# A change to a kernel

A Trainium2 kernel in raw Bass. Each change is traced through the code before it is run; then its result is given, and at the end why.

## The inputs

From the reference program:

~~~python
D_MODEL = 2048
BATCH = 1
SEQ = 256
DEPTH = 2
CHUNK = 64
N_MIXERS = 2
Q_BLOCK = 128
MLA_HEADS = 16
QK_NOPE = 128
QK_ROPE = 64
V_HEAD = 128
Q_LORA = 512
KV_LORA = 512
ROPE_THETA = 10000.0
MLA_QK = QK_NOPE + QK_ROPE
MLA_WIDTH = MLA_HEADS * V_HEAD
MLA_IN = Q_LORA + KV_LORA + QK_ROPE + MLA_WIDTH
ML_HEADS = 8
ML_QK = 128
ML_V = 256
ML_QK_WIDTH = ML_HEADS * ML_QK
ML_WIDTH = ML_HEADS * ML_V
CONV_W = 4
ML_IN = 2 * ML_QK_WIDTH + 2 * ML_WIDTH + 2 * ML_HEADS + ML_WIDTH
ALPHA = (2 * DEPTH) ** 0.25
BETA = (8 * DEPTH) ** -0.25
EPS = 1e-6
DEPTH_2 = 1
HEAD_DIM = 128
N_HEADS_A = D_MODEL // 256
N_KV_A = max(1, N_HEADS_A // 4)
N_HEADS_B = D_MODEL // 256
GRID_W = 64
NA_ROWS = 8
NA_COLS = 16
ROPE_AXIS_DIM = HEAD_DIM // 2
D_FF = -(-(8 * D_MODEL) // (3 * 256)) * 256
NORM_EPS = 1e-6
D_IN = sum(IN_SPLITS)
_drawn_inputs = setup_inputs
def setup_inputs(seed=0):
    out = dict(first_inputs(seed))
    for name, value in second_inputs(seed + 1).items():
        if name != "x":
            out[name + "_2"] = value
    return out
def setup_inputs(seed=0):
    import zlib
    import numpy as np
    out = dict(_drawn_inputs(seed))
    spreads = {}
    factors = {'mla_q_norm': 8.0,
     'mla_kv_norm': 8.0,
     'ml_conv_b': 8.0,
     'ml_head_norm': 8.0,
     'b_ada_2': 3.21,
     'norm1_w_2': 8.0,
     'q_norm_w_2': 8.0,
     'k_norm_w_2': 8.0,
     'nat_rpb_2': 8.0,
     'norm2_w_2': 3.644}
    for name, (base, spread) in spreads.items():
        noise = np.random.default_rng([zlib.crc32(name.encode()), seed]).standard_normal(out[name].shape)
        drawn = base * np.exp(spread * noise) if base else spread * noise
        out[name] = __import__('jax').numpy.asarray(drawn.astype(out[name].dtype))
    for name, factor in factors.items():
        out[name] = (out[name] * factor).astype(out[name].dtype)
    return out
~~~

## The kernel

This version passes the check below. Parts that the changes do not touch are left out, as marked.

~~~python
from contextlib import ExitStack
import concourse.bass as bass
from concourse import mybir
import numpy as np
ALU = mybir.AluOpType
ACT = mybir.ActivationFunctionType
AX_X = mybir.AxisListType.X
F32 = mybir.dt.float32
F32R = mybir.dt.float32r
I32 = mybir.dt.int32
P = 128
SEQ = 256
TOK = SEQ // P
D = 2048
KD = D // P
COLS = 1024
HALF = 512
RING = 4
# ... lines 19 to 53 left out
B_LO = B_VOZ + 96
B_QA = B_LO + 32
# ... lines 56 to 58 left out
B_VB = B_KB + 16
B_MERGE = B_VB + 16
B_WO = B_MERGE + 96
B_FFN = B_WO + 32
B_DOWN = B_FFN + 16 * FFN_PASSES
TURN_PLAN = (
    "c:dve kr@0:act krt@0:act krT@0:act z1@1:act cT@0:split8 qr@1:act qn0@0:act qn1@1:act qrT@0:dve kn0@1:dve "
# ... lines 66 to 73 stand in the diff
LAST_IN_GROUP = {}
FREED = {}
# ... lines 76 to 87 left out
    FREED[_name] = (_kind, _total[_kind])
# ... lines 89 to 99 left out
BANKS_BEFORE = {_name: 4 * _n for _n, _name in enumerate(
    ("cT", "x1Ta", "x1Tb", "yTa", "yTb", "hTa", "hTb", "mTa", "mTb", "h2Ta", "h2Tb"))}
TURN_COUNT = {}
for _name in GROUP:
# ... lines 104 to 111 stand in the diff
CASTS = {}
for _slot in range(48):
# ... lines 114 to 136 left out
def two_block_kernel(nc, positions, x, xT, pack, const, gate_b, qk_norm, rpbT, mla_w_in, mla_w_qb, mla_w_kvb,
# ... lines 138 to 141 left out
    with ExitStack() as ctx:
        def at(name, kb, shape, dt=F32):
            return nc.alloc_sbuf_tensor_at(name, shape, dt, offset=BASE + int(kb * K))
# ... lines 145 to 149 left out
        XH = at("XH", 48, [P, KD, SEQ], F32R)
        XL = at("XL", 64, [P, KD, SEQ], F32R)
        X = at("X", 80, [P, TOK, D])
        ada_raw = at("ada_raw", 96, [P, RING, HALF])
        acc_g = at("acc_g", 104, [P, D])
        acc_s = at("acc_s", 112, [P, 2, D])
# ... lines 156 to 183 left out
        oz = at("oz", 176.5, [P, TOK, D])
        z_tmp = at("z_tmp", 136, [P, TOK, COLS])
        decay = at("decay", 192.5, [P, 2, 384])
        select = at("select", 195.5, [8, ML_H, P])
        h_norm = at("h_norm", 160, [P, TOK, D])
        qa_tok = at("qa_tok", 128, [P, TOK, N_A, HD])
        yaL = at("yaL", 128, [P, N_A, SEQ], F32R)
        g_row = at("g_row", 136, [P, D])
        qaT = at("qaT", 144, [P, N_A, SEQ])
        yaH = at("yaH", 144, [P, N_A, SEQ], F32R)
        qbT = at("qbT", 152, [P, N_A, SEQ])
        ybH = at("ybH", 152, [P, N_A, SEQ], F32R)
        kbT = at("kbT", 160, [P, N_A, SEQ])
        ybL = at("ybL", 160, [P, N_A, SEQ], F32R)
        vb_tok = at("vb_tok", 168, [P, TOK, N_A * HD])
        sig_a = [at("sig_a0", 104, [P, TOK, COLS]), at("sig_a1", 168, [P, TOK, COLS])]
        sig_b = [at("sig_b0", 176, [P, TOK, COLS]), at("sig_b1", 184, [P, TOK, COLS])]
        kva_tok = at("kva_tok", 176, [P, TOK, 4, HD])
        kaT = at("kaT", 180, [P, N_KV, SEQ])
        na_bias = at("na_bias", 182, [P, GRID_W, N_A, REL_R])
        prob2 = at("prob2", 194, [P, 3, SEQ])
        probT2 = at("probT2", 197, [P, 2, SEQ])
        merged = sig_a
# ... lines 207 to 212 left out
        tmp = at("tmp", 200, [P, COLS])
        ident = at("ident", 204, [P, P])
        ones = at("ones", 204.5, [P, P])
        pk = at("pk", 205, [P, N_PACK])
        c_act = at("c_act", 206, [P, 16])
        mods = at("mods", 206.0625, [P, 2, 16])
        A_col = at("A_col", 206.1875, [P, 16])
        st = at("st", 206.25, [P, TOK, 4, 6])
        mvar = at("mvar", 206.4375, [P, TOK, 2])
        ss = at("ss", 206.46875, [P, 32])
# ... lines 223 to 260 left out
        ps = ctx.enter_context(nc.psum_tensor("ps", [P, 8 * HALF], F32))
        w_landed = [sem(f"w_landed{i}") for i in range(RING)]
        hi_ready, lo_ready = sem("hi_ready"), sem("lo_ready")
        block_done = sem("block_done")
# ... lines 265 to 269 left out
        freed_sem = {"act": sem("act_freed"), "dve": sem("dve_freed"), "split": tile_split, "taps": taps_done,
                     "product": product_done}
        ada_landed = [sem(f"ada_landed{i}") for i in range(RING)]
        ada_used = sem("ada_used")
# ... lines 274 to 277 left out
        def ev(name):
            if name not in events:
                events[name] = sem("e_" + name)
            return events[name]
# ... lines 282 to 299 left out
        def complete(name):
            if name in BANKS_BEFORE:
                return tiles_turned, BANKS_BEFORE[name] + 4
            return (block_done, LAST_BLOCK[name]) if name in LAST_BLOCK else (turn_done, TURN_COUNT[name])
        def grp(name):
            return GROUP[name] * 4 * HALF
# ... lines 306 to 310 left out
        def landed(n, j):
            two = max(0, min(n + 1, B_DOWN) - B_FFN)
            two = (two + RING - 1 - j) // RING if two > 0 else 0
# ... lines 314 to 324 stand in the diff
        x_starts = (0, 2, 4, 8, 12, KD)
        X_PARTS = len(x_starts) - 1
        def x_part(q):
            return slice(x_starts[q], x_starts[q + 1])
# ... lines 329 to 332 left out
        def _(sp):
# ... lines 334 to 390 left out
            def blocks(n0, nb, w, c0, beside):
# ... lines 392 to 449 left out
            with sp.Fori(0, FFN_PASSES) as q:
                with sp.Fori(0, KD // RING) as g:
                    for j in range(RING):
                        for part, mat in enumerate((w_gate[0], w_up[0])):
                            sp.wait_ge(lo_ready, 16 * q + (RING * g + (B_FFN + j - RING + 1)))
# ... lines 455 to 463 left out
            for c in range(2):
                for q in range(c, 2):
                    cols_ = slice(q * COLS + c * HALF, q * COLS + (c + 1) * HALF)
                    sp.wait_ge(ev(f"result{q}"), 2 + c - q)
                    sp.dma_start(out[0, P:2 * P, cols_], X[:, 1, cols_]).then_inc(ev("stored"), 16)
            sp.wait_ge(ev("stored"), 96)
        @block.gpsimd
        def _(pool):
            def load(name, dst, src):
                pool.dma_start(dst, src).then_inc(ev(name), 16)
            def cst(name, p0=0, p1=P):
                o, n = CONST[name]
# ... lines 476 to 488 stand in the diff
                    with pool.Fori(1, KD // RING) as g:
                        four(0, g, True)
                    u0 = 1
                with pool.Fori(u0, u1) as u:
                    with pool.Fori(0, KD // RING) as g:
                        four(u, g, True)
            def init_acc(acc, b0, n, zeroed):
                for o in range(0, n, HALF):
                    nc.gpsimd.memset(acc[:, o:o + HALF], 0.0).then_inc(acc_zero, 1)
                pool.wait_ge(acc_zero, zeroed)
                pool.dma_start(acc[0:1, :], b_ada[0:1, b0:b0 + n]).then_inc(bias_landed, 16)
# ... lines 500 to 512 left out
            nc.gpsimd.memset(small_raw[:, :, :], 0.0).then_inc(ev("small_zero"), 1)
            pool.wait_ge(ev("small_zero"), 1)
# ... lines 515 to 521 stand in the diff
            load("select", select[:, :, :].rearrange(flat), cst("select", 0, 8))
            row = N_A * REL_R
            for half in range(2):
                load("padded", padded[half, PAD_ROWS:PAD_ROWS + REL_C, :].rearrange("j (h i) -> j h i", h=N_A),
                     rpbT[:, :, 5 - half:5 - half + REL_R])
# ... lines 527 to 543 stand in the diff
            pool.wait_ge(*complete("ffn10"))
            load("final_row", *bcast(final_row[:, :], final_w))
        @block.scalar
        def _(act):
            own = [0]
            def link(ins):
                own[0] += 1
                ins.then_inc(s_act, 1)
                act.wait_ge(s_act, own[0])
            def hi_block(n, j, count):
                act.wait_ge(w_landed[j], count)
                if not isinstance(n, int) or n >= RING:
                    act.wait_ge(block_done, n - RING + 1)
                nc.scalar.copy(hi[:, j, :], raw[:, j, :]).then_inc(hi_ready, 1)
# ... lines 558 to 565 left out
            def rest(n0, nb, g0=1):
                c0 = landed(n0, 0)
                with act.Fori(g0, nb // RING) as g:
                    for j in range(RING):
                        hi_block(RING * g + (n0 + j), j, 16 * g + c0)
            def rest_blocks(n0, b0, b1, before=lambda b: None):
                for b in range(b0, b1):
                    before(b)
                    hi_block(n0 + b, b % RING, landed(n0 + b, b % RING))
            def turn(name):
                act.wait_ge(*complete(name))
                return grp(name)
            def bank_turned(name, n):
                act.wait_ge(tiles_turned, BANKS_BEFORE[name] + n + 1)
            def each_tok(name, dst, func=None, scale=1.0, width=COLS, src=lambda ap: ap, first=None):
# ... lines 581 to 590 left out
                ins.then_inc(freed_sem["act"], 1)
            def whole(name, dst, scale=1.0, width=4 * HALF):
                g = turn(name)
# ... lines 594 to 604 stand in the diff
                        act.wait_ge(tile_split, SPLIT_BASE[names[0]] + kk // 2)
                    ins = nc.scalar.activation(tmp[:, (kk % 4) * SEQ:(kk % 4 + 1) * SEQ],
                                               ps[:, g + k * SEQ:g + (k + 1) * SEQ], ACT.Identity,
                                               scale=gain(kk), bias=shift(kk))
                    if kk % 2 or kk == 0:
                        ins.then_inc(ev(event), 1)
            def half_squares(q, event, scratch, toks=range(TOK)):
                for tok in toks:
                    act.wait_ge(ev(event), 2 * q + tok + 1)
                    nc.scalar.activation(scratch(tok, q), X[:, tok, q * COLS:(q + 1) * COLS], ACT.Square,
                                         accum_out=ss[:, 2 * q + tok:2 * q + tok + 1]).then_inc(ev("x_squares"), 1)
            def rms_tile(n, squares):
                act.wait_ge(ev("x_squares"), squares)
                act.wait_ge(ev("rms"), n)
                for q in range(2):
                    c = slice(q * COLS, (q + 1) * COLS)
                    nc.scalar.mul(h_norm[:, 0, c], X[:, 0, c], ry[:, 0:1]).then_inc(ev("h_norm0"), 1)
            def x_hi(q):
                act.wait_ge(ev(f"xT{q}"), 16)
                nc.scalar.copy(XH[:, x_part(q), :], xT_raw[:, x_part(q), :]).then_inc(ev("x_hi"), 1)
# ... lines 625 to 627 left out
            nc.scalar.copy(hi[:, 0, 0:HALF], raw[:, 0, 0:HALF]).then_inc(ev("hi0_half"), 1)
            act.wait_ge(w_landed[0], 16)
            nc.scalar.copy(hi[:, 0, HALF:COLS], raw[:, 0, HALF:COLS]).then_inc(hi_ready, 1)
# ... lines 631 to 634 left out
            def inputs_before(b):
                if b % RING == 0:
                    x_hi(b // RING + 1)
                if b == 15:
                    act.wait_ge(ev("small1"), 16)
                    nc.scalar.copy(small_parts[:, :, 0, :], small_raw[:, :, :]).then_inc(ev("small_hi"), 1)
# ... lines 641 to 648 left out
            for i in range(4):
                if i >= 2:
                    act.wait_ge(ev("c_squares"), i - 1)
                nc.scalar.activation(tmp[:, (i % 2) * HALF:(i % 2 + 1) * HALF], ps[:, g + i * HALF:g + (i + 1) * HALF],
                                     ACT.Square, accum_out=ss[:, i:i + 1]).then_inc(ev("c_squares"), 1)
            def key_rope_before(b):
                if b == 9:
                    act.wait_ge(*complete("kr"))
                    nc.scalar.copy(krf[:, :], ps[:, grp("kr"):grp("kr") + SEQ]).then_inc(freed_sem["act"], 1)
# ... lines 658 to 664 left out
            ins.then_inc(freed_sem["act"], 1)
# ... lines 666 to 740 left out
            nc.scalar.copy(mods[:, 0, :], columns("ada1a", 0)).then_inc(freed_sem["act"], 1)
# ... lines 742 to 786 left out
            def heads_before(b):
# ... lines 788 to 791 left out
                if b >= 9 and (b - 9) % 4 == 0:
                    h = (b - 9) // 4
                    for tok in range(TOK):
# ... lines 795 to 798 left out
                        nc.scalar.activation(tmp[:, (u % 4) * ML_V:(u % 4 + 1) * ML_V], h_tok[:, h, tok, :], ACT.Square,
                                             accum_out=ss[:, u:u + 1]).then_inc(M2["sq"], 1)
# ... lines 801 to 817 left out
            for q in range(2):
                act.wait_ge(ev("row_made"), q + 1)
                cols_ = slice(q * COLS, (q + 1) * COLS)
                nc.scalar.activation(h_norm[:, 0, cols_], ps[:, row0_at(q):row0_at(q) + COLS], ACT.Square,
                                     accum_out=ss[:, 2 * q:2 * q + 1]) \
                  .then_inc(ev("x_squares" if q else "first_squares"), 1)
                nc.scalar.copy(X[:, 0, cols_], ps[:, row0_at(q):row0_at(q) + COLS]).then_inc(ev("row_copied"), 1)
            for q in range(2):
                cols_ = slice(q * COLS, (q + 1) * COLS)
                act.wait_ge(ev("x2_rows"), 1 + q)
                nc.scalar.activation(h_norm[:, 1, cols_], X[:, 1, cols_], ACT.Square,
                                     accum_out=ss[:, 1 + 2 * q:2 + 2 * q]) \
                  .then_inc(ev("x_squares" if q else "first_squares"), 1)
            act.wait_ge(ev("row_copied"), 2)
            rms_tile(1, 1)
            act.wait_ge(ev("rms"), 2)
# ... lines 834 to 840 stand in the diff
            first4(B_KVA)
            each_tok("qa", lambda t: qa_tok[:, t].rearrange(flat))
            rest(B_KVA, 8)
# ... lines 844 to 847 left out
            whole("qb", qbT[:, :, :].rearrange(flat), HD_SCALE)
            rest(B_KB, 16)
# ... lines 850 to 857 stand in the diff
                    whole("kaT", kaT[:, :, :].rearrange(flat), width=2 * SEQ)
            rest_blocks(B_VB, 4, 16, turned_before)
            first3(B_MERGE)
            each_tok("vb", lambda t: vb_tok[:, t, :])
            fourth(B_MERGE)
            def blk_step(i):
                if i < 32:
# ... lines 865 to 868 left out
                    nc.scalar.activation(prob2[:, i % 3, :], ps[:, o:o + SEQ], ACT.Exp, bias=nmax2[:, i:i + 1],
                                         accum_out=rsum2[:, i:i + 1]).then_inc(A3["exped"], 1)
# ... lines 871 to 877 left out
                if i >= 4 and i % 2 == 0:
# ... lines 879 to 881 left out
                    nc.scalar.copy(H[:, hh, :], ps[:, value_slot:value_slot + SEQ]).then_inc(A3["hi"], 1)
            def gate_half(name, tok, dst):
# ... lines 884 to 886 left out
                else:
                    act.wait_ge(*complete(name))
                    nc.scalar.activation(dst[:, 1, :], T(name, 1), ACT.Sigmoid).then_inc(freed_sem["act"], 1)
            for slot in range(48):
# ... lines 891 to 894 left out
                if slot in (14, 16):
                    gate_half("ga0", (slot - 14) // 2, sig_a[0])
                if slot in (30, 32):
                    act.wait_ge(A3["summed"], N_A)
# ... lines 899 to 905 stand in the diff
            for n in range(3):
                first4(B_MERGE + 72 + 8 * n)
                rest(B_MERGE + 72 + 8 * n, 8)
# ... lines 909 to 923 left out
            rest(B_WO + 16, 16)
            scratch = lambda t, q: h_norm[:, t, q * COLS:(q + 1) * COLS]
            half_squares(1, "x3", scratch, (0,))
# ... lines 927 to 936 stand in the diff
                nc.scalar.activation(tmp[:, :].rearrange("p (t n) -> p t n", t=TOK), gate_up(g)[:, :, 0, :],
                                     ACT.Silu).then_inc(ev("ffn_silu"), 1)
# ... lines 939 to 963 left out
            for tok in range(TOK):
                if tok == 0:
                    half_squares(1, "x4", lambda t, q: xsq[:, 2 * t + q, :], (tok,))
                else:
                    for c in range(2):
                        act.wait_ge(ev("x4"), 4 + c)
                        nc.scalar.activation(xsq[:, 3, c * HALF:(c + 1) * HALF],
                                             X[:, 1, COLS + c * HALF:COLS + (c + 1) * HALF], ACT.Square,
                                             accum_out=ss[:, 3 * (c + 1):3 * (c + 1) + 1]).then_inc(ev("x_squares"), 1)
                    act.wait_ge(ev("last_weighted"), 1)
                    nc.scalar.mul(X[:, 0, COLS:], last_x[:, :], ry[:, 0:1]).then_inc(ev("result2"), 1)
                act.wait_ge(ev("rms"), 5 + tok)
                for c in range(tok + 1):
                    cols_ = slice(c * HALF, (c + 1) * HALF) if tok else slice(0, COLS)
                    nc.scalar.mul(X[:, tok, cols_], X[:, tok, cols_], ry[:, tok:tok + 1]).then_inc(ev("result0"), 1)
            act.wait_ge(ev("result0"), 3)
            act.dma_start(out[0, P:2 * P, HALF:COLS], X[:, 1, HALF:COLS]).then_inc(ev("stored"), 16)
        @block.vector
        def _(dve):
            own = [0]
            def mark(ins):
                own[0] += 1
                ins.then_inc(s_dve, 1)
                return own[0]
            def after(n):
                dve.wait_ge(s_dve, n)
            def link(ins):
                after(mark(ins))
# ... lines 992 to 1011 left out
            def rest(n0, nb, name=None, hooks=(), g0=1):
                if name not in ADA_BESIDE and not hooks:
                    with dve.Fori(g0, nb // RING) as g:
                        for j in range(RING):
                            lo_block(RING * g + (n0 + j), j)
                    return
                rest_blocks(n0, RING, nb, nb, name, hooks)
            def rest_blocks(n0, b0, b1, nb, name=None, hooks=(), before=lambda b: None, beside=None):
                name, start = beside or (name, 0)
                nb -= start
                count = ADA_BESIDE.get(name, 0)
                for b in range(b0, b1):
                    before(b)
                    lo_block(n0 + b, b % RING)
                    done = b - start - RING
                    for m in range(count * done // (nb - RING), count * (done + 1) // (nb - RING)):
                        ada_block((ADA_FIRST[name] + m) // KD, (ADA_FIRST[name] + m) % KD)
                    if done < len(hooks):
                        hooks[done]()
            def turn(name):
                dve.wait_ge(*complete(name))
                return grp(name)
            def free(ins):
                ins.then_inc(freed_sem["dve"], 1)
# ... lines 1036 to 1459 left out
            def norm_factors(u0):
                if u0:
                    dve.wait_ge(M2["y"], u0)
                dve.wait_ge(M2["sq"], u0 + 8)
                rsqrt(8, 1.0 / ML_V, ss[:, u0:u0 + 8])
            def gated(u0, n):
                dve.wait_ge(ev("z_used"), 1 + u0 // 8)
# ... lines 1467 to 1512 left out
            rest_blocks(B_LO, 9, 10, 16, "lo0")
            split_y("yTb", 8, range(4, 8))
# ... lines 1515 to 1526 stand in the diff
                dve.wait_ge(ev("x_squares"), n_squares)
                if src is None:
                    src = ss[:, 4 + tok:5 + tok]
                    link(nc.vector.tensor_tensor(src, ss[:, tok:tok + 1], ss[:, 2 + tok:3 + tok], ALU.add))
                rsqrt(1, 1.0 / D, src, ev("rms"), at=tok)
            def normalise_second(halves):
                for half in halves:
                    cols_ = slice(half * COLS, (half + 1) * COLS)
                    nc.vector.tensor_scalar(h_norm[:, 1, cols_], X[:, 1, cols_], ry[:, 1:2], None, ALU.mult) \
                      .then_inc(ev("h_norm1"), 1)
# ... lines 1537 to 1542 left out
            def x2_rows(tok):
                for q in range(2):
                    cols_ = slice(q * COLS, (q + 1) * COLS)
                    dve.wait_ge(ev(f"x2_weighted{tok}"), q + 1)
                    nc.vector.scalar_tensor_tensor(out=X[:, tok, cols_], in0=X[:, tok, cols_],
                                                   scalar=ry[:, tok:tok + 1], in1=row_b[:, cols_], op0=ALU.mult,
                                                   op1=ALU.add).then_inc(ev("x2_rows"), 1)
# ... lines 1550 to 1553 left out
            last_residual("lo1", 1)
            x2_weighted(1)
# ... lines 1556 to 1562 stand in the diff
            lo_block(B_QA, 0)
# ... lines 1564 to 1570 stand in the diff
            def norm_heads(x, heads, which):
                sq = tmp[:, 0:heads * HD].rearrange("p (h e) -> p h e", e=HD)
# ... lines 1573 to 1579 left out
                def gain():
# ... lines 1581 to 1584 left out
            def rope_heads(x, heads, tok, event):
# ... lines 1586 to 1598 left out
                def sums():
                    mark(nc.vector.tensor_tensor(x0, t[0], t[1], ALU.subtract))
                    nc.vector.tensor_tensor(x1, t[2], t[3], ALU.add).then_inc(ev(event), 1)
                    roped[0] += 1
                    dve.wait_ge(ev(event), roped[0])
                return [products, products2, sums]
            def wait_tables():
                dve.wait_ge(ev("tables2"), 64)
                dve.wait_ge(freed_sem["act"], FREED["qa"][1])
            def wait_kva():
                dve.wait_ge(freed_sem["act"], FREED["kva"][1])
# ... lines 1610 to 1615 left out
            rest(B_QB, 16, "qb", [wait_tables] + steps[0:10])
# ... lines 1617 to 1685 left out
            for n, name in enumerate(("oa0", "ob0", "oa1", "ob1")):
# ... lines 1687 to 1692 left out
                dve.wait_ge(freed_sem["act"], FREED[("ga", "gb")[n % 2] + str(q)][1])
                for tok in range(TOK):
                    if n == 3:
# ... lines 1696 to 1698 left out
                        dve.wait_ge(*(complete(name) if tok else (ev("ob1_half"), 1)))
# ... lines 1700 to 1717 left out
            def gated_token(name, q, tok, row, event):
                xs = X[:, tok, q * COLS:(q + 1) * COLS]
                ins = nc.vector.tensor_tensor(tmp[:, :], T(name, tok), row[:, q * COLS:(q + 1) * COLS], ALU.mult)
                if tok == 0:
                    link(ins)
                else:
                    free(ins)
                    dve.wait_ge(freed_sem["dve"], FREED[name][1])
                nc.vector.tensor_tensor(xs, xs, tmp[:, :], ALU.add).then_inc(ev(event), 1)
                dve.wait_ge(ev(event), 2 * q + tok + 1)
# ... lines 1728 to 1733 left out
            dve.wait_ge(freed_sem["act"], FREED["g1"][1])
            gated_residual("wo0", 0, g_row, "x3")
            rest(B_WO + 16, 16, "wo1")
# ... lines 1737 to 1748 stand in the diff
                up = gate_up(grp(f"ffn{p}"))[:, :, 1, :]
                t = tmp[:, :].rearrange("p (t n) -> p t n", t=TOK)
# ... lines 1751 to 1761 left out
            for p in range(FFN_PASSES):
# ... lines 1763 to 1770 left out
                else:
                    rest(n0, nb, g0=2)
            first4(B_DOWN + KF)
# ... lines 1774 to 1780 stand in the diff
                  .then_inc(ev("x4_weighted"), 1)
            rest(B_DOWN + KF, KF, g0=2)
            dve.wait_ge(ev("down1_half"), 1)
# ... lines 1784 to 1790 stand in the diff
                o = grp("down1") + (2 + c) * HALF
                t = tmp[:, c * HALF:(c + 1) * HALF]
                link(nc.vector.tensor_tensor(t, ps[:, o:o + HALF], g2_row[:, cols_], ALU.mult))
# ... lines 1794 to 1804 stand in the diff
                                               in1=final_row[:, cols_], op0=ALU.mult, op1=ALU.mult) \
                  .then_inc(ev("result1"), 1)
        @block.tensor
        def _(pe):
            mm = nc.tensor.matmul
            def start(name):
                if LAST_IN_GROUP[name] is not None:
                    kind, n = FREED[LAST_IN_GROUP[name]]
                    pe.wait_ge(freed_sem[kind], n)
                return grp(name)
# ... lines 1815 to 1826 left out
            def token_major(name, n0, nb, H, L, need=None, width=COLS, per_block=1, blocks=None,
                            then=lambda b: None, half_done=False, first_free=None):
                b0, b1 = blocks or (0, nb)
                g = start(name) if b0 == 0 and first_free is None else grp(name)
                if first_free is not None:
                    pe.wait_ge(*first_free)
                for b in range(b0, b1 - RING if half_done else b1):
                    pe.wait_ge(lo_ready, n0 + b + 1)
                    for sub in range(per_block):
                        if need is not None:
                            pe.wait_ge(*need(b * per_block + sub))
                        for tok in range(TOK):
                            if first_free is not None and b == 0 and tok == 1:
                                start(name)
                            ins = token_part(g, nb * per_block, H, L, b, tok, per_block, sub)
                    ins.then_inc(block_done, 1)
                    then(b)
                if half_done:
                    for b in range(b1 - RING, b1):
                        pe.wait_ge(lo_ready, n0 + b + 1)
                        if need is not None:
                            pe.wait_ge(*need(b))
                        ins = token_part(g, nb, H, L, b, 0)
                    ins.then_inc(ev(name + "_half"), 1)
                    if half_done == "quarters":
                        for b in range(b1 - RING, b1):
                            ins = token_part(g, nb, H, L, b, 1, cs=(0,))
                        ins.then_inc(ev(name + "_three"), 1)
                    for b in range(b1 - RING, b1):
                        token_part(g, nb, H, L, b, 1, cs=(1,) if half_done == "quarters" else None) \
                            .then_inc(block_done, 1)
# ... lines 1858 to 1910 left out
            def turn_first(name, src, ready, order):
                g = grp(name)
                ends = order[3::4] if order[0][1] != order[1][1] else order[1::2] if order[0][1] == TOK - 1 else ()
                for k, tok in order:
                    if k == 0:
                        pe.wait_ge(*ready[tok])
                    o = g + k * SEQ + tok * P
                    ins = nc.tensor.transpose(ps[:, o:o + P], src[:, tok, k * P:(k + 1) * P], ident[:, :])
                    if (k, tok) in ends:
                        ins.then_inc(tiles_turned, 1)
# ... lines 1921 to 1925 left out
            def unread(o, n):
                for _i in range(n):
                    mm(ps[:, o:o + P], ones[:, :], ones[:, :], start=True, stop=True, skip_group_check=True)
# ... lines 1929 to 1976 left out
            def mla_scores(h):
# ... lines 1978 to 1983 left out
                for blk, (o, nk) in enumerate(MLA_UNITS):
# ... lines 1985 to 1987 left out
                    ins = mm(dst, qrT[:, hd // 2, t], krT[:, hd % 2, 0:nk], start=False, stop=True,
                             skip_group_check=True)
# ... lines 1990 to 2035 left out
            def out_part(b, tok):
# ... lines 2037 to 2041 left out
                if b == 0 and tok == 1:
                    pe.wait_ge(freed_sem["act"], FREED["z0"][1])
# ... lines 2044 to 2060 left out
            for slot in range(16):
                for part in range(2):
                    if slot < RING:
                        out_part(2 * (slot % 2) + part, slot // 2)
                    else:
                        out_part(slot, part)
                mla_step(8 + slot, 1)
# ... lines 2068 to 2083 stand in the diff
            turn_first("x1Ta", X, x1_ready, first_token)
            turn_first("x1Ta", X, x1_ready, second_token)
# ... lines 2086 to 2095 left out
            def prepare_heads():
                pe.wait_ge(freed_sem["act"], FREED["mo_1"][1])
# ... lines 2098 to 2105 left out
            def head_scores(h):
# ... lines 2107 to 2109 left out
                mm(ps[:, b:b + SEQ], select[:, h, :], ge[:, :], start=True, stop=True,
                   skip_group_check=True).then_inc(M2["bc"], 1)
# ... lines 2112 to 2116 left out
                mm(ps[:, b + SEQ:b + SEQ + P], kk[:, P:SEQ], qq[:, P:SEQ], start=True, stop=True,
                   skip_group_check=True).then_inc(M2["st"], 1)
# ... lines 2119 to 2141 left out
            token_major("mz1", B_VOZ + 80, 16, XH, XL, then=lambda b: heads_after(16 + b),
                        first_free=(ev("mz0_first"), 1))
# ... lines 2144 to 2147 left out
            token_major("lo0", B_LO, 16, XH, XL, y_tiles, blocks=(0, 1), first_free=(ev("mz1_first"), 1))
            transposes("yTa", operand_tiles(oz, 0)[8:], {0: (M2["h"], 15), 4: (M2["h"], 16)})
            token_major("lo0", B_LO, 16, XH, XL, y_tiles, blocks=(1, 7))
            pe.wait_ge(M2["y"], 16)
            transposes("yTb", operand_tiles(oz, 8))
            token_major("lo0", B_LO, 16, XH, XL, y_tiles, blocks=(7, 16))
            token_major("lo1", B_LO + 16, 16, XH, XL, half_done=True)
            def ada_row(name, units):
                g = start(name)
                pe.wait_ge(ada_used, 16 * units)
                for n in range(4):
                    ins = mm(ps[:, g + n * HALF:g + (n + 1) * HALF], ones[:, :], acc_g[:, n * HALF:(n + 1) * HALF],
                             start=True, stop=True, skip_group_check=True)
                done(ins)
# ... lines 2162 to 2165 left out
            for n in range(4):
                o = row0_at(n // 2) + n % 2 * HALF
                mm(ps[:, o:o + HALF], ident[:, :], row_b[:, n * HALF:(n + 1) * HALF], start=True, stop=False,
                   skip_group_check=True)
            for n in range(4):
                o = row0_at(n // 2) + n % 2 * HALF
                pe.wait_ge(ev("x2_weighted0"), n // 2 + 1)
                ins = mm(ps[:, o:o + HALF], scale0[:, :], X[:, 0, n * HALF:(n + 1) * HALF], start=False, stop=True,
# ... lines 2174 to 2187 stand in the diff
            token_major("qa", B_QA, 16, XH, XL, h_tiles, blocks=(5, 16))
            token_major("kva", B_KVA, 8, XH, XL, per_block=2)
# ... lines 2190 to 2197 stand in the diff
                                       for tok in range(TOK)])
                if b == 11:
# ... lines 2200 to 2203 left out
            def blk_step(i):
                if i == 0:
                    pe.wait_ge(freed_sem["act"], FREED["vb"][1])
                if i < 32:
# ... lines 2208 to 2212 left out
                    mm(ps[:, o:o + SEQ], q, k, start=True, stop=True, skip_group_check=True).then_inc(A3["scored"], 1)
                if i >= 4 and i % 2 == 0:
# ... lines 2215 to 2219 left out
                    for t in range(TOK):
                        v = vb_tok[:, t, h * HD:(h + 1) * HD] if h < N_A \
                            else kva_tok[:, t, N_KV + (h - N_A) // (N_A // N_KV), :]
                        ins = mm(ps[:, o:o + SEQ], v, probT2[:, t, :], start=(t == 0), stop=(t == TOK - 1),
                                 skip_group_check=True)
# ... lines 2225 to 2234 left out
            def gate_slot(slot):
# ... lines 2236 to 2246 left out
                for b in (base + 2 * pair, base + 2 * pair + 1):
                    if tok == 0:
                        pe.wait_ge(lo_ready, n0 + b + 1)
                    if b == 0:
# ... lines 2251 to 2253 left out
                        else:
                            pe.wait_ge(freed_sem["act"], FREED[last][1])
# ... lines 2256 to 2260 left out
            start("ga0")
            for slot in range(48):
                gate_slot(slot)
# ... lines 2264 to 2270 stand in the diff
            pe.wait_ge(ev("merged"), 2)
            transposes("mTa", operand_tiles(merged[0], 0))
            m_tiles = lambda k: (tile_split, SPLIT_BASE["mTa"] + k // 2 + 1)
            token_major("wo0", B_WO, 16, XH, XL, m_tiles, blocks=(0, 5), first_free=(ev("ob1_first"), 1))
# ... lines 2275 to 2285 stand in the diff
                for f in range(4):
                    for tok in range(TOK):
# ... lines 2288 to 2293 left out
            h2_tiles = chunks_ready("h2Ta")
# ... lines 2295 to 2363 left out
~~~

## The check

Each version is built for the chip and then run in the instruction-level simulator with its race detector on. The run must end, and the outputs must be finite and agree with the reference within bounds. A version can fail by a data race, a semaphore race, a deadlock, NaN or inf, wrong values, a read of memory that it has not written, or a refusal by the build. The simulator fills memory that was never written with NaN and refuses most reads of bytes that still belong to an earlier tile.

## Change 1, to the kernel above

~~~diff
--- before.py
+++ after.py
@@ -66,8 +66,8 @@
     "kn1@0:act v0@1:act v1@0:act z0@1:act mo0@1:dve mo1@0:dve "
     "ada1a@1:act x1Ta@1:split5 mlq@0:taps8 x1Tb:split4 mlk@1:taps8 mv0:act gates:dve mv1@1:act mo_0:act mo_1:act mz0:act mz1@0:act "
     "yTa:split8 lo0:dve yTb:split8 lo1@1:dve "
-    "ada1@0:dve hTa@1:split5 qa:act hTb:split4 kva@1:act qb:act kb:act g1@1:act qaT@1:act kaT@1:act vb@0:act "
-    "ga0@1:act ga1@1:act gb0@1:act gb1:act oa0:dve ob0:dve oa1:dve ob1:dve mTa:split4 wo0:dve mTb:split4 wo1@1:dve "
+    "ada1@0:dve hTa@1:split5 ada2s@0:act qa@0:act hTb:split4 kva@1:act qb:act kb:act qaT@1:act kaT@1:act vb@0:act "
+    "ga0@1:act ga1@1:act gb0@1:act g1@1:act gb1@0:act oa0@1:dve ob0:dve oa1:dve ob1:dve mTa:split4 wo0:dve mTb:split4 wo1@1:dve "
     "ada2@0:dve h2Ta:split5 ffn0:product1 h2Tb@1:split4 ffn1@1:product1").split() \
     + [f"ffn{i}:product1" for i in range(2, FFN_PASSES)] + ["down0:dve", "g2:act", "down1@0:dve"]
 GROUP = {}
@@ -104,8 +104,8 @@
     if _name not in LAST_BLOCK and _name not in BANKS_BEFORE:
         TURN_COUNT[_name] = len(TURN_COUNT) + 1
 ADA_BESIDE = {"z1": 16, "kv": 12, "z0": 16, "mo0": 16, "mo1": 14, "mlq": 0, "mlk": 4, "mv0": 16, "mv1": 16, "mo_0": 16,
-              "mo_1": 16, "mz0": 6, "mz1": 6, "lo0": 16, "lo1": 14,
-              "qa": 8, "kb": 12, "vb": 16, "ga0": 12, "ga1": 12, "gb0": 12, "gb1": 16, "oa0": 6, "ob0": 6, "oa1": 6,
+              "mo_1": 16, "mz0": 8, "mz1": 8, "lo0": 18, "lo1": 16,
+              "qa": 0, "kb": 12, "vb": 16, "ga0": 12, "ga1": 12, "gb0": 12, "gb1": 16, "oa0": 6, "ob0": 6, "oa1": 6,
               "ob1": 6, "wo0": 12, "wo1": 12}
 for _p in range(1, 9):
     ADA_BESIDE[f"ffn{_p}"] = 8
@@ -314,11 +314,11 @@
             return 16 * (n // RING + 1 + two)
         def acc_part(u):
             vec, part = u // 4, (u % 4) * HALF
-            if vec in (2, 5):
-                return acc_g[:, part:part + HALF], 1 if vec == 2 else 3
-            return acc_s[:, vec % 3, part:part + HALF], 0 if vec < 2 else 2
+            if vec in (3, 5):
+                return acc_g[:, part:part + HALF], 2 if vec == 3 else 4
+            return acc_s[:, vec % 2, part:part + HALF], (0, 0, 1, None, 3)[vec]
         flat = "p a b -> p (a b)"
-        COPIES = {"ada1a": P, "ada1": P // 2, "ada2": P // 2}
+        COPIES = {"ada1a": P, "ada1": P // 2, "ada2s": P // 2, "ada2": P // 2}
         def columns(name, n):
             o = grp(name) + KD * n * COPIES[name]
             return ps[:, o:o + KD * COPIES[name]].rearrange("p (k c) -> p k c", k=KD)[:, :, 0]
@@ -476,13 +476,13 @@
                 return const[p0:p1, o:o + n]
             def bcast(dst, row):
                 return dst, row.partition_broadcast(P)
-            def ada_units(u0, u1):
+            def ada_units(u0, u1, column=0):
                 def four(u, g, wait):
                     for j in range(RING):
                         if wait:
                             pool.wait_ge(ada_used, 16 * u + (RING * g + (j - RING + 1)))
                         pool.dma_start(ada_raw[:, j, :],
-                                       w_ada[0][bass.ds((RING * g + j) * P, P), bass.ds(u * HALF, HALF)]) \
+                                       w_ada[0][bass.ds((RING * g + j) * P, P), bass.ds((u + column) * HALF, HALF)]) \
                             .then_inc(ada_landed[j], 16)
                 if u0 == 0:
                     four(0, 0, False)
@@ -515,7 +515,8 @@
             for half in range(2):
                 load("small2", small_raw[:, :, 32 * half:32 * half + 8],
                      ml_w_in[0][:, 6144 + 8 * half:6152 + 8 * half].rearrange("(k p) n -> p k n", p=P))
-            init_acc(acc_g[:, :], 2 * D, D, 12)
+            init_acc(acc_s[:, 0, :], 3 * D, D, 12)
+            init_acc(acc_g[:, :], 2 * D, D, 16)
             ada_units(5, 6)
             pool.wait_ge(*complete("gates"))
             load("causal", causal[:, :], cst("causal"))
@@ -527,17 +528,18 @@
                 for end, r0 in enumerate((0, PAD_ROWS + REL_C)):
                     load("padded", padded[half, r0:r0 + PAD_ROWS, :].rearrange("j c -> (j c)")
                          .rearrange("(p n) -> p n", p=32), cst("zeros", 64 * half + 32 * end, 64 * half + 32 * end + 32))
-            ada_units(6, 10)
-            ada_units(10, 12)
+            ada_units(6, 8)
+            ada_units(8, 12, 4)
             pool.wait_ge(*complete("ada1"))
             pool.wait_ge(tile_split, SPLIT_BASE["hTa"] + 5)
-            init_acc(acc_s[:, :, :].rearrange(flat), 3 * D, 2 * D, 20)
+            init_acc(acc_s[:, 1, :], 4 * D, D, 20)
             pool.wait_ge(ev("padded"), 96)
             for qc in range(GRID_W):
                 src = bass.AP(padded.tensor, padded.offset + (GRID_W - 1 - qc) * row,
                               [[(2 * GRID_W - 1) * row, 2], [1, GRID_W * row]])
                 load("bias", na_bias[qc::GRID_W, :, :, :].rearrange("p c h i -> p (c h i)"), src)
-            ada_units(12, 20)
+            ada_units(12, 16, -4)
+            ada_units(16, 20)
             pool.wait_ge(*complete("mTa"))
             init_acc(acc_g[:, :], 5 * D, D, 24)
             ada_units(20, N_UNITS)
@@ -594,11 +596,13 @@
                 src = ps[:, g:g + width]
                 (nc.scalar.mul(dst, src, scale) if scale != 1.0 else nc.scalar.copy(dst, src)) \
                     .then_inc(freed_sem["act"], 1)
-            def operand_part(names, part, event, gain, shift):
+            def operand_part(names, part, event, gain, shift, after_fourth=lambda: None):
                 name = names[part]
                 g = grp(name)
                 for k in range(8):
                     kk = 8 * part + k
+                    if k == 4:
+                        after_fourth()
                     if k % 2 == 0:
                         bank_turned(name, k // 2)
                     if kk >= 4 and kk % 2 == 0:
@@ -834,7 +838,10 @@
             nc.scalar.mul(h_norm[:, 1, COLS:], X[:, 1, COLS:], ry[:, 1:2]).then_inc(ev("h_norm1_rest"), 1)
             act.wait_ge(freed_sem["dve"], FREED["ada1"][1])
             modulated = (lambda k: A_col[:, k:k + 1], lambda k: mods[:, 0, k:k + 1])
-            operand_part(("hTa", "hTb"), 0, "h_full", *modulated)
+            def second_shift():
+                turn("ada2s")
+                nc.scalar.copy(mods[:, 1, :], columns("ada2s", 1)).then_inc(freed_sem["act"], 1)
+            operand_part(("hTa", "hTb"), 0, "h_full", *modulated, after_fourth=second_shift)
             rest_blocks(B_QA, 4, 8)
             operand_part(("hTa", "hTb"), 1, "h_full", *modulated)
             rest_blocks(B_QA, 8, 16)
@@ -850,8 +857,6 @@
             first4(B_VB)
             whole("kb", kbT[:, :, :].rearrange(flat))
             def turned_before(b):
-                if b == 11:
-                    whole("g1", g_row[:, :])
                 if b == 13:
                     whole("qaT", qaT[:, :, :].rearrange(flat), HD_SCALE)
                 if b == 15:
@@ -899,7 +904,7 @@
                     gate_half("ga1", (slot - 30) // 2, sig_a[1])
             act.wait_ge(A3["lo"], 2 * N_A)
             each_tok("gb0", lambda t: sig_b[0][:, t, :], ACT.Sigmoid)
-            rest(B_MERGE + 48, 16)
+            rest_blocks(B_MERGE + 48, 4, 16, lambda b: whole("g1", g_row[:, :]) if b == 11 else None)
             first4(B_MERGE + 64)
             each_tok("gb1", lambda t: sig_b[1][:, t, :], ACT.Sigmoid)
             rest(B_MERGE + 64, 8)
@@ -927,10 +932,15 @@
             for j in range(2):
                 hi_block(B_FFN + j, j, landed(B_FFN + j, j))
             rms_tile(3, 5)
-            half_squares(1, "x3", scratch, (1,))
-            for j in range(2, RING):
-                hi_block(B_FFN + j, j, landed(B_FFN + j, j))
+            hi_block(B_FFN + 2, 2, landed(B_FFN + 2, 2))
+            for c in range(2):
+                act.wait_ge(ev("x3"), 4 + c)
+                nc.scalar.activation(h_norm[:, 1, COLS + c * HALF:COLS + (c + 1) * HALF],
+                                     X[:, 1, COLS + c * HALF:COLS + (c + 1) * HALF], ACT.Square,
+                                     accum_out=ss[:, 3 * (c + 1):3 * (c + 1) + 1]).then_inc(ev("x_squares"), 1)
+            hi_block(B_FFN + 3, 3, landed(B_FFN + 3, 3))
             act.wait_ge(freed_sem["dve"], FREED["ada2"][1])
+            modulated = (modulated[0], lambda k: mods[:, 1, k:k + 1])
             operand_part(("h2Ta", "h2Tb"), 0, "h2_full", *modulated)
             def ffn_silu(p):
                 g = turn(f"ffn{p}")
@@ -1515,12 +1525,10 @@
             rest_blocks(B_LO, 10, 16, 16, "lo0")
             first4(B_LO + 16)
             residual("lo0", 0, lambda: rest_blocks(B_LO + 16, 4, 5, 16, "lo1"))
-            def modulation(name, norm, shift):
+            def modulation(name, norm):
                 turn(name)
-                if shift:
-                    mark(nc.vector.tensor_copy(mods[:, 0, :], columns(name, 0)))
                 o = PACK[norm][0]
-                free(nc.vector.scalar_tensor_tensor(out=A_col[:, :], in0=columns(name, int(shift)), scalar=1.0,
+                free(nc.vector.scalar_tensor_tensor(out=A_col[:, :], in0=columns(name, 0), scalar=1.0,
                                                     in1=pk[:, o:o + 16], op0=ALU.add, op1=ALU.mult))
             rest_blocks(B_LO + 16, 5, 16, 16, "lo1")
             def rms_token(tok, n_squares, src):
@@ -1556,7 +1564,7 @@
             x2_rows(1)
             dve.wait_ge(ev("first_squares"), 1)
             rms_token(0, 1, None)
-            modulation("ada1", "norm1", False)
+            modulation("ada1", "norm1")
             dve.wait_ge(ev("first_squares"), 2)
             rms_token(1, 2, None)
             normalise_second((0,))
@@ -1564,7 +1572,7 @@
             split_operand(0, "h_full", B_QA)
             rest_blocks(B_QA, 4, 8, 16)
             split_operand(1, "h_full", B_QA)
-            rest_blocks(B_QA, 8, 16, 16, beside=("qa", 4))
+            rest_blocks(B_QA, 8, 16, 16)
             first4(B_KVA)
             rest(B_KVA, 8, "kva")
             first4(B_QB)
@@ -1737,12 +1745,26 @@
             dve.wait_ge(ev("wo1_half"), 1)
             gated_token("wo1", 1, 0, g_row, "x3")
             rms_token(0, 5, None)
-            turn("wo1")
-            gated_token("wo1", 1, 1, g_row, "x3")
+            for c in range(2):
+                dve.wait_ge(*(complete("wo1") if c else (ev("wo1_three"), 1)))
+                cols_ = slice(COLS + c * HALF, COLS + (c + 1) * HALF)
+                o = grp("wo1") + (2 + c) * HALF
+                t = tmp[:, c * HALF:(c + 1) * HALF]
+                ins = nc.vector.tensor_tensor(t, ps[:, o:o + HALF], g_row[:, cols_], ALU.mult)
+                if c:
+                    free(ins)
+                    dve.wait_ge(freed_sem["dve"], FREED["wo1"][1])
+                else:
+                    link(ins)
+                nc.vector.tensor_tensor(X[:, 1, cols_], X[:, 1, cols_], t, ALU.add).then_inc(ev("x3"), 1)
+            dve.wait_ge(ev("x_squares"), 6)
+            link(nc.vector.tensor_tensor(ss[:, 3:4], ss[:, 3:4], ss[:, 1:2], ALU.add))
+            modulation("ada2", "norm2")
+            dve.wait_ge(ev("x_squares"), 7)
+            link(nc.vector.tensor_tensor(ss[:, 6:7], ss[:, 6:7], ss[:, 3:4], ALU.add))
+            rms_token(1, 7, ss[:, 6:7])
+            normalise_second((0,))
             lo_block(B_FFN, 0)
-            rms_token(1, 6, None)
-            normalise_second((0,))
-            modulation("ada2", "norm2", True)
             normalise_second((1,))
             split_operand(0, "h2_full", B_FFN)
             def ffn_product(p):
@@ -1774,7 +1796,7 @@
             dve.wait_ge(freed_sem["act"], FREED["g2"][1])
             gated_residual("down0", 0, g2_row, "x4")
             rest_blocks(B_DOWN + KF, 4, 8, KF)
-            dve.wait_ge(ev("x_squares"), 8)
+            dve.wait_ge(ev("x_squares"), 9)
             dve.wait_ge(ev("final_row"), 16)
             for tok in range(TOK):
                 nc.vector.tensor_tensor(X[:, tok, 0:COLS], X[:, tok, 0:COLS], final_row[:, 0:COLS], ALU.mult) \
@@ -1784,7 +1806,7 @@
             gated_token("down1", 1, 0, g2_row, "x4")
             nc.vector.tensor_tensor(last_x[:, :], X[:, 0, COLS:], final_row[:, COLS:], ALU.mult) \
               .then_inc(ev("last_weighted"), 1)
-            rms_token(0, 9, None)
+            rms_token(0, 10, None)
             def last_quarter(c):
                 dve.wait_ge(*(complete("down1") if c else (ev("down1_three"), 1)))
                 cols_ = slice(COLS + c * HALF, COLS + (c + 1) * HALF)
@@ -1794,11 +1816,11 @@
                 nc.vector.tensor_tensor(X[:, 1, cols_], X[:, 1, cols_], t, ALU.add).then_inc(ev("x4"), 1)
             last_quarter(0)
             last_quarter(1)
-            dve.wait_ge(ev("x_squares"), 10)
+            dve.wait_ge(ev("x_squares"), 11)
             link(nc.vector.tensor_tensor(ss[:, 3:4], ss[:, 3:4], ss[:, 1:2], ALU.add))
-            dve.wait_ge(ev("x_squares"), 11)
+            dve.wait_ge(ev("x_squares"), 12)
             link(nc.vector.tensor_tensor(ss[:, 6:7], ss[:, 6:7], ss[:, 3:4], ALU.add))
-            rms_token(1, 11, ss[:, 6:7])
+            rms_token(1, 12, ss[:, 6:7])
             for c in range(2):
                 cols_ = slice(COLS + c * HALF, COLS + (c + 1) * HALF)
                 nc.vector.scalar_tensor_tensor(out=X[:, 1, cols_], in0=X[:, 1, cols_], scalar=ry[:, 1:2],
@@ -2068,16 +2090,15 @@
                 mla_step(9 + slot, 0)
             pe.wait_ge(A1["lo"], MLA_H)
             token_major("mo1", B_MO + 16, 16, YH, YL, half_done="quarters")
-            def ada_columns(name, vecs, units):
-                g = start(name)
+            def ada_columns(name, vec, units, n=0, g=None):
+                g = start(name) if g is None else g
                 pe.wait_ge(ada_used, 16 * units)
-                for n, vec in enumerate(vecs):
-                    for k in range(KD):
-                        o = g + (KD * n + k) * COPIES[name]
-                        ins = mm(ps[:, o:o + COPIES[name]], acc_s[:, vec, k * P:(k + 1) * P],
-                                 ones[:, 0:COPIES[name]], start=True, stop=True, skip_group_check=True)
+                for k in range(KD):
+                    o = g + (KD * n + k) * COPIES[name]
+                    ins = mm(ps[:, o:o + COPIES[name]], acc_s[:, vec, k * P:(k + 1) * P],
+                             ones[:, 0:COPIES[name]], start=True, stop=True, skip_group_check=True)
                 done(ins)
-            ada_columns("ada1a", (0,), 4)
+            ada_columns("ada1a", 0, 4)
             start("x1Ta")
             x1_ready = [(ev("normed0"), 1), (ev("normed1"), 1)]
             first_token, second_token = ([(k, tok) for k in range(8)] for tok in range(TOK))
@@ -2174,14 +2195,16 @@
                          skip_group_check=True)
                 if n % 2:
                     ins.then_inc(ev("row_made"), 1)
-            ada_columns("ada1", (1,), 8)
+            ada_columns("ada1", 1, 8)
+            pe.wait_ge(ev("row_copied"), 1)
             start("hTa")
+            ada_columns("ada2s", 0, 12, 1, grp("ada2s"))
             pe.wait_ge(ev("row_copied"), 2)
-            unread(grp("hTa"), 8)
             turn_first("hTa", h_norm, h_ready, first_token)
             turn_first("hTa", h_norm, h_ready, second_token)
             h_tiles = chunks_ready("hTa")
-            token_major("qa", B_QA, 16, XH, XL, h_tiles, blocks=(0, 5))
+            token_major("qa", B_QA, 16, XH, XL, h_tiles, blocks=(0, 5),
+                        first_free=(freed_sem["dve"], FREED["ada1"][1]))
             pe.wait_ge(ev("h_norm0"), 2)
             pe.wait_ge(ev("h_norm1_rest"), 1)
             transposes("hTb", operand_tiles(h_norm, 8))
@@ -2190,8 +2213,6 @@
             feature_major("qb", B_QB, 16, XH, XL)
             feature_major("kb", B_KB, 16, XH, XL)
             def vb_after(b):
-                if b == 6:
-                    ada_row("g1", 12)
                 if b == 9:
                     pe.wait_ge(ev("qk_roped"), 2)
                     transposes("qaT", [(h * SEQ + tok * P, qa_tok[:, tok, h, :]) for h in range(N_A)
@@ -2264,7 +2285,7 @@
                 if slot < 36:
                     blk_step(slot)
             pe.wait_ge(A3["lo"], 2 * N_A)
-            token_major("gb1", B_MERGE + 48, 16, XH, XL)
+            token_major("gb1", B_MERGE + 48, 16, XH, XL, then=lambda b: ada_row("g1", 16) if b == 6 else None)
             for n, name in enumerate(("oa0", "ob0", "oa1", "ob1")):
                 token_major(name, B_MERGE + 64 + 8 * n, 8, *((yaH, yaL) if n % 2 == 0 else (ybH, ybL)),
                             half_done=n == 3)
@@ -2275,11 +2296,12 @@
             pe.wait_ge(ev("merged"), 4)
             transposes("mTb", operand_tiles(merged[1], 0))
             token_major("wo0", B_WO, 16, XH, XL, m_tiles, blocks=(5, 16))
-            token_major("wo1", B_WO + 16, 16, XH, XL, half_done=True)
+            token_major("wo1", B_WO + 16, 16, XH, XL, half_done="quarters")
             h2_ready = [(ev("h_norm0"), 3), (ev("h_norm1"), 2)]
-            ada_columns("ada2", (0, 1), 20)
+            ada_columns("ada2", 1, 20)
             start("h2Ta")
-            turn_first("h2Ta", h_norm, h2_ready, [(k, t) for k in range(8) for t in range(TOK)])
+            turn_first("h2Ta", h_norm, h2_ready, first_token)
+            turn_first("h2Ta", h_norm, h2_ready, second_token)
             def turn_product(p):
                 pe.wait_ge(ev("ffn_product"), p + 1)
                 g = grp(f"ffn{p}")
~~~

### Trace

1. Hunks in order.
 - Plan: adds `ada2s@0:act`, puts `qa@0`, moves `g1@1` between gb0 and `gb1@0`, sets `oa0@1`.
 - ADA_BESIDE: mz0/mz1 8, lo0 18, lo1 16, qa 0.
 - `acc_part`: new vector-to-buffer map and bias indices. COPIES gains ada2s.
 - Pool: column offset in `ada_units`; split inits of `acc_s` and `acc_g`; swapped column ranges.
 - ACT: `after_fourth` hook, `second_shift` into `mods[:, 1, :]`, g1 moved into gb1's following blocks, quarter squares for x3.
 - DVE: `modulation` without shift, qa block call, quarters of wo1, `x_squares` targets shifted by one.
 - PE: `ada_columns` for one vector, ada2s, `first_free` on qa, g1 in gb1, wo1 in quarters, two-pass h2Ta.

2. Plan and count order. ACT frees ada2s (at k == 4 of hTa), then qa, which is plan order. Later it frees gb0, then g1 at b == 11, then gb1, matching the plan again. PE reaches ada1, ada2s, qaT, kaT, g1 in plan order, so TURN_COUNT's consecutive numbers hold for these.

3. Ada block totals. Before z1..mo1: 16+12+16+16+14 = 74. Then 0+4+64+8+8+18+16 = 118, total 192 = 12 units at the end of lo1. That serves `ada_columns("ada2s", 0, 12, ...)`. Then kb 12, vb 16, ga0/ga1/gb0 36 give 256 = 16 units before gb1, so `ada_row("g1", 16)` is met. gb1 16, the four oa/ob 24, wo0/wo1 24 give 320 = 20 units for `ada_columns("ada2", 1, 20)`. `rest_blocks(B_QA, 8, 16, 16)` has name None and count 0, matching `"qa": 0`. No starvation shows here.

4. Which weights go to which accumulator? Units and vectors, vec = u // 4:
 - Units 8..11, vec 2: columns u + 4 = 12..15, which are vector 3 of the modulation (bias 3*D). Buffer `acc_s[:, 2 % 2]` = slot 0. The init is `init_acc(acc_s[:, 0, :], 3 * D, ...)` and ada2s reads slot 0. Consistent.
 - Units 12..15, vec 3: columns 8..11, bias 2*D, buffer acc_g. g1 reads `acc_g`. Consistent.
 - Units 16..19, vec 4: columns 16..19, bias 4*D. Buffer: `acc_s[:, vec % 2, ...]` = 4 % 2 = slot 0.
 - Units 20..23, vec 5: acc_g, bias 5*D. Consistent.
 The vec 4 row needs checking against its init and its reader.

5. For vec 4 the init is `init_acc(acc_s[:, 1, :], 4 * D, D, 20)`: slot 1 is zeroed and gets the bias in its row 0. The reader is `ada_columns("ada2", 1, 20)`, whose matmul takes `acc_s[:, vec, k * P:(k + 1) * P]` with vec = 1: slot 1. Before the change `vec % 3` gave 4 % 3 = 1, agreeing. Now units 16..19 add into slot 0, on top of the finished shift vector, and slot 1 keeps the bias alone. Could another printed line move the products to slot 1? None does; ada_block's body is left out, but `acc_part(u)` is the only printed map, and units 8..11 need it to give slot 0.

6. Consequence: `modulation("ada2", "norm2")` forms A_col = (columns("ada2", 0) + 1) * norm2 with the scale missing its whole projection of the condition through w_ada. A_col is the gain of every h2 operand (`modulated[0]`), so the whole FFN input is wrong, channel by channel. Values stay finite: slot 1 was zeroed and written.

7. Is that wrong access also a race? DVE's adds to slot 0 begin at block 256, in gb1. The PE read of slot 0 for ada2s precedes the hTa transposes in PE order, and DVE has split those tiles and handled many blocks after. Bias indices (0, 0, 1, None, 3) with 2 and 4 for acc_g match inits 0..4 in issue order, so the landing wait for vec 4 names slot 1's init, whose memset and bias precede the ada2 matmul if ada_block waits on it as the second tuple item suggests. Ordered, only misdirected.

8. Early memset of slot 0: `init_acc(acc_s[:, 0, :], 3 * D, D, 12)` must follow PE's ada1a read of slot 0. It precedes `ada_units(5, 6)` and the gates wait. The waits before it are in the lines left out (500 to 512), so this ordering cannot be read here. Slot 1's init does have `pool.wait_ge(*complete("ada1"))` before it.

9. PSUM of ada2s: 64 copies times 16 columns is 1024 floats, so n = 1 occupies banks 2 and 3 of group 0, while ada1 has banks 0 and 1. ada2s skips `start`, but `pe.wait_ge(ev("row_copied"), 1)` follows ACT's square and copy of row half 0; row0_at itself is left out. DVE reading ada1 while PE writes ada2s touches different banks, as the Trainium skill's PSUM page requires against collisions. qa token 0 writes banks 0 and 1 after `first_free=(freed_sem["dve"], FREED["ada1"][1])`, and token 1 after `start(name)`, which awaits ada2s's release by ACT.

10. `second_shift` deadlock? ACT waits for ada2s's turn, PE issues it before the hTa transposes, needing row_copied 1, which ACT has already produced, 192 blocks, which DVE ends in lo1, and through `start("hTa")` lo1's release, which DVE gives before it waits for ada1. No cycle. `mods[:, 1, :]` is read by ACT much later, for h2Ta, after a chain through PE's wait for that release.

11. x3 and squares. x3 counts: wo0 gives 2, wo1 token 0 gives 3, quarters give 4 and 5; ACT waits `4 + c`. x_squares: 5 after token 0, then 6 and 7; DVE waits 6, 7 and rms_token(1, 7). Later targets 9, 10, 11, 12 are each one higher. `wo1_three` comes from `half_done == "quarters"`; DVE then reads bank 2 while PE finishes bank 3. `tmp` halves are disjoint. For h2Ta the second pass begins with tok 1 = TOK - 1, so `order[1::2]` gives 4 increments, and the first pass gives none, total 4 as BANKS_BEFORE needs.

12. g1 in group 1: start awaits gb0's release; oa0@1 then awaits g1's. The acc_g reload for vector 5 follows `complete("mTa")`, which is after g1. Sound.

13. Weighing: one fault is certain on every schedule: scale2's products land in slot 0 and the reader takes slot 1. It yields finite wrong numbers. A possible race on the early memset stays undecided, behind left-out lines. Forecast: the run ends and the output disagrees with the reference; the only doubt is how large the projection is against the bounds.

Verdict before the run: it gives wrong values (chance of passing: 5 in 100).

### Result

The version failed with a data race.

~~~text
RaceCondition: Single-core race (core 0)
READ(acc_g_56) without proper synchronization with prior op WRITE(sig_a0_101) which is Activation instruction #638, but this READ is only synchronized with Activation instructions through #637.
Prior Instruction I-4622 : ACT Activation wait:S[block_done]>=356 out=[dt.float32@sig_a0_101_set+1024:[[2048, 128], [1, 1024]]] in=[dt.float32@ps_set+3072:[[4096, 128], [1, 1024]], 0, 1, 0] func=ActivationFunctionType.Sigmoid  update:S[act_freed]++1
Current Instruction I-8703 : DVE TensorScalarPtr wait:S[ada_landed0]>=944 out=[dt.float32@acc_g_56_set+1024:[[2048, 128], [1, 512]]] in=[dt.float32@ada_raw_55_set:[[2048, 128], [1, 512]], dt.float32@c_act_120_set+8:[[16, 128], [1, 1]], dt.float32@acc_g_56_set+1024:[[2048, 128], [1, 512]]] op0=AluOpType.mult reverse0=False op1=AluOpType.add reverse1=False apply_transpose=False is_tensor_scalar_addr=False is_scalar_tensor_tensor=True is_tensor_tensor_scan=False negate_second_output=False  update:S[ada_used]++1
~~~

## Trying a fix

DVE reads `acc_g` from element 1024 without waiting for ACT #638, the sigmoid into `sig_a0` from element 1024. Both buffers start at 104 and take 8 KiB. The wait `ada_landed0` >= 944 is the 59th fill, block 232: unit 14, part 2, vec 3. `if vec in (3, 5):` now keeps the g1 sum in `acc_g` until gb1, while ga0's gates fill `sig_a0` at slots 14 and 16. A wait alone would leave the sum overwritten. It needs other memory: `acc_s` slot 1, free after ada1, initialised with 2*D and read by `ada_row`. Vec 4 already maps to slot 0, so its init and reader must follow, which also mends step 5's fault.

~~~diff
--- before.py
+++ after.py
@@ -315,7 +315,7 @@
         def acc_part(u):
             vec, part = u // 4, (u % 4) * HALF
-            if vec in (3, 5):
-                return acc_g[:, part:part + HALF], 2 if vec == 3 else 4
-            return acc_s[:, vec % 2, part:part + HALF], (0, 0, 1, None, 3)[vec]
+            if vec == 5:
+                return acc_g[:, part:part + HALF], 4
+            return acc_s[:, vec % 2, part:part + HALF], (0, 0, 1, 2, 3)[vec]
         flat = "p a b -> p (a b)"
         COPIES = {"ada1a": P, "ada1": P // 2, "ada2s": P // 2, "ada2": P // 2}
@@ -517,5 +517,4 @@
                      ml_w_in[0][:, 6144 + 8 * half:6152 + 8 * half].rearrange("(k p) n -> p k n", p=P))
             init_acc(acc_s[:, 0, :], 3 * D, D, 12)
-            init_acc(acc_g[:, :], 2 * D, D, 16)
             ada_units(5, 6)
             pool.wait_ge(*complete("gates"))
@@ -531,7 +530,7 @@
             ada_units(6, 8)
             ada_units(8, 12, 4)
-            pool.wait_ge(*complete("ada1"))
+            pool.wait_ge(*complete("ada2s"))
             pool.wait_ge(tile_split, SPLIT_BASE["hTa"] + 5)
-            init_acc(acc_s[:, 1, :], 4 * D, D, 20)
+            init_acc(acc_s[:, 1, :], 2 * D, D, 16)
             pool.wait_ge(ev("padded"), 96)
             for qc in range(GRID_W):
@@ -540,4 +539,5 @@
                 load("bias", na_bias[qc::GRID_W, :, :, :].rearrange("p c h i -> p (c h i)"), src)
             ada_units(12, 16, -4)
+            init_acc(acc_s[:, 0, :], 4 * D, D, 20)
             ada_units(16, 20)
             pool.wait_ge(*complete("mTa"))
@@ -2174,9 +2174,9 @@
             token_major("lo0", B_LO, 16, XH, XL, y_tiles, blocks=(7, 16))
             token_major("lo1", B_LO + 16, 16, XH, XL, half_done=True)
-            def ada_row(name, units):
+            def ada_row(name, units, acc=acc_g):
                 g = start(name)
                 pe.wait_ge(ada_used, 16 * units)
                 for n in range(4):
-                    ins = mm(ps[:, g + n * HALF:g + (n + 1) * HALF], ones[:, :], acc_g[:, n * HALF:(n + 1) * HALF],
+                    ins = mm(ps[:, g + n * HALF:g + (n + 1) * HALF], ones[:, :], acc[:, n * HALF:(n + 1) * HALF],
                              start=True, stop=True, skip_group_check=True)
                 done(ins)
@@ -2286,5 +2286,6 @@
                     blk_step(slot)
             pe.wait_ge(A3["lo"], 2 * N_A)
-            token_major("gb1", B_MERGE + 48, 16, XH, XL, then=lambda b: ada_row("g1", 16) if b == 6 else None)
+            token_major("gb1", B_MERGE + 48, 16, XH, XL,
+                        then=lambda b: ada_row("g1", 16, acc_s[:, 1, :]) if b == 6 else None)
             for n, name in enumerate(("oa0", "ob0", "oa1", "ob1")):
                 token_major(name, B_MERGE + 64 + 8 * n, 8, *((yaH, yaL) if n % 2 == 0 else (ybH, ybL)),
@@ -2299,5 +2300,5 @@
             token_major("wo1", B_WO + 16, 16, XH, XL, half_done="quarters")
             h2_ready = [(ev("h_norm0"), 3), (ev("h_norm1"), 2)]
-            ada_columns("ada2", 1, 20)
+            ada_columns("ada2", 0, 20)
             start("h2Ta")
             turn_first("h2Ta", h_norm, h2_ready, first_token)
~~~

Only vec 5 still uses `acc_g`, after mTa has read `merged[0]`, so the overlap with `sig_a0` is gone. Zero counts run 12, 16, 20, 24, and the bias indices follow that order. Slot 0 is cleared again only after ada2s has read it, and its bias load starts after DVE has consumed the 2*D bias. The remaining risks are the left-out body of `ada_block` and a fault in the later quarters of wo1, which the failed run did not reach. Chance of passing: 77 in 100.

The patched version passed the check.

The pass confirms that vec 3, its init and g1's reader work in `acc_s` slot 1, and vec 4, its init and ada2's reader in slot 0; the patched version was not run on a chip. It cures the fault and keeps g1's later place. It gives up an early start: the 4*D init and bias load now follow `ada_units(12, 16, -4)`. Waiting on `complete("ada2s")` was not tested alone.

## Why change 1 failed

Two buffers placed on the same bytes may not both hold live values in the same byte at the same time, whatever waits surround them. Formerly `ada_row("g1", 12)` at b == 6 of vb ended the sum's life before ga0's gates, and the refill followed `complete("mTa")`. A chip would be harmed: either order destroys gate or accumulator data, and the Trainium skill's architecture page says engines synchronize only through semaphores. The message itself reports only the missing order between the two accesses.

The trace in hindsight. Step 4 closed "buffer acc_g. g1 reads `acc_g`. Consistent." and step 12 closed "Sound." Both followed the buffer by name and assumed that its bytes stayed its own for the longer life. No step set the two `at(...)` offsets side by side. With step 3's own count, 36 of vector 3's blocks fall beside ga0, ga1 and gb0, so the printed `gate_half("ga0", (slot - 14) // 2, sig_a[0])` lands inside that life.

Step 13 therefore left only the early memset as a possible race, and its forecast that the run ends with wrong values was false. The patched version keeps that memset in its place and passed, race detector included.

Steps 5 and 6 name a separate fault that the printed lines support: vector 4 adds into slot 0 while `ada_columns("ada2", 1, 20)` reads slot 1. The run stopped before any values were compared, so its effect was not seen. The patched version does not have it: vector 4's init and its reader now both name slot 0.

To carry over. When a change makes a buffer at a fixed offset live longer or moves its reader later, list every other `at(...)` whose byte range overlaps it and check that none holds a live value in a shared byte within that byte's new lifetime, and that a wait or an explicit drain orders the last use of each shared byte through one before its first write through the other.
